# A change to a kernel

A Trainium2 kernel in Tile for eight cores. Each change is traced through the code before it is run; then its result is given, and at the end why.

## The inputs

From the reference program:

~~~python
D_MODEL = 1024
BATCH = 1
SEQ = 512
DEPTH = 1
ATT_PATTERNS = ((128, 1), (512, 4), (2048, 16))
ATT_GROUPS = len(ATT_PATTERNS)
ATT_HEADS = 8
ATT_HEAD_DIM = 64
ATT_WIDTH = ATT_HEADS * ATT_HEAD_DIM
ATT_BLOCK = 128
RWKV_WIDTH = D_MODEL
RWKV_HEAD_DIM = 64
RWKV_HEADS = RWKV_WIDTH // RWKV_HEAD_DIM
DECAY_LORA = 64
AAA_LORA = 64
GATE_LORA = 160
D_FF = 2816
CONV_WIDTH = 3
N_BRANCHES = 2
ATT_IN = ATT_GROUPS * 3 * ATT_WIDTH
RWKV_IN = 3 * RWKV_WIDTH + DECAY_LORA + AAA_LORA + GATE_LORA
GATE_IN = N_BRANCHES * D_MODEL
N_IN = ATT_IN + RWKV_IN + GATE_IN
RMS_EPS = 1e-6
GN_EPS = 64e-5
kernel_name = 'hybrid_dilated_attn_rwkv7_convffn_adaln'
_drawn_inputs = setup_float32
def setup_float32(seed: int = 0) -> dict:
    key = jax.random.key(0)
    ks = iter(jax.random.split(key, 32))
    f32 = jnp.float32
    L, D, C = DEPTH, D_MODEL, RWKV_WIDTH
    def nrm(shape, scale):
        return jax.random.normal(next(ks), shape, f32) * scale
    ramp = (jnp.arange(C, dtype=f32) / (C - 1)) ** 0.85
    inputs = {}
    inputs['x'] = nrm((BATCH, SEQ, D), 1.0)
    inputs['c'] = nrm((BATCH, D), 1.0)
    inputs['w_ada'] = nrm((L, D, 6 * D), 0.3 * D ** -0.5)
    inputs['b_ada'] = nrm((L, 6 * D), 0.02)
    inputs['norm1_w'] = 1.0 + nrm((L, D), 0.05)
    inputs['w_in'] = nrm((L, D, N_IN), D ** -0.5)
    inputs['b_gate'] = nrm((L, GATE_IN), 0.1)
    inputs['mu_shift'] = jax.random.uniform(next(ks), (L, RWKV_IN), f32)
    inputs['w0'] = -6.5 + 5.0 * ramp + nrm((L, C), 0.1)
    inputs['w2'] = nrm((L, DECAY_LORA, C), 0.1 * DECAY_LORA ** -0.5)
    inputs['a0'] = nrm((L, C), 0.1)
    inputs['a2'] = nrm((L, AAA_LORA, C), AAA_LORA ** -0.5)
    inputs['g2'] = nrm((L, GATE_LORA, C), GATE_LORA ** -0.5)
    inputs['k_k'] = 0.85 + nrm((L, C), 0.05)
    inputs['k_a'] = 1.0 + nrm((L, C), 0.05)
    inputs['r_k'] = nrm((L, RWKV_HEADS, RWKV_HEAD_DIM), 0.1)
    inputs['lnx_w'] = 1.0 + nrm((L, C), 0.05)
    inputs['lnx_b'] = nrm((L, C), 0.02)
    inputs['w_att_out'] = nrm((L, ATT_WIDTH, D), ATT_WIDTH ** -0.5)
    inputs['w_rwkv_out'] = nrm((L, C, D), C ** -0.5)
    inputs['w_o'] = nrm((L, D, D), D ** -0.5)
    inputs['norm2_w'] = 1.0 + nrm((L, D), 0.05)
    inputs['w_up'] = nrm((L, D, 2 * D_FF), D ** -0.5)
    inputs['conv_w'] = nrm((L, CONV_WIDTH, 2 * D_FF), CONV_WIDTH ** -0.5)
    inputs['conv_b'] = nrm((L, 2 * D_FF), 0.02)
    inputs['w_down'] = nrm((L, D_FF, D), D_FF ** -0.5)
    inputs['norm_f_w'] = 1.0 + nrm((D,), 0.05)
    return inputs
def setup_float32(seed=0):
    import zlib
    import numpy as np
    out = dict(_drawn_inputs(seed))
    spreads = {}
    factors = {'b_ada': 3.007,
     'norm1_w': 5.862,
     'b_gate': 8.0,
     'w2': 64.0,
     'a0': 8.0,
     'k_k': 200.0,
     'k_a': 7.638,
     'lnx_w': 200.0,
     'lnx_b': 200.0,
     'norm2_w': 29.544,
     'conv_b': 64.0,
     'w0': 6.216}
    for name, (base, spread) in spreads.items():
        noise = np.random.default_rng([zlib.crc32(name.encode()), seed]).standard_normal(out[name].shape)
        drawn = base * np.exp(spread * noise) if base else spread * noise
        out[name] = __import__('jax').numpy.asarray(drawn.astype(out[name].dtype))
    for name, factor in factors.items():
        out[name] = (out[name] * factor).astype(out[name].dtype)
    return out
def setup_inputs():
    return {k: jnp.asarray(v).astype(jnp.bfloat16) for k, v in setup_float32(0).items()}
~~~

## The kernel

This version passes the check below. Parts that the changes do not touch are left out, as marked.

~~~python
import concourse.bass as bass
from concourse import mybir
from concourse.libnrt import ArmIdentity
from concourse.replica_groups import get_dma_mask_from_physical
BF = mybir.dt.bfloat16
F32 = mybir.dt.float32
AF = mybir.ActivationFunctionType
ALU = mybir.AluOpType
AX = mybir.AxisListType
PSUM = bass.MemoryType.PSUM
GROUPS = [list(range(8))]
ALL = ("core_a", "core_b", "hbm")
ATT_IN = 4608
LOW = ATT_IN + 3072
GATE = LOW + 288
NEG = -1.0e9
ARMS = [ArmIdentity(k, n=512) for k in range(512)]
CORE = {(a.node_id_4, a.logical): a.pa for a in ARMS}
def input_shard_spec():
    s = {n: (None, ALL) for n in ("w0", "a0", "k_k", "k_a", "lnx_w", "lnx_b", "b_gate")}
    s["r_k"] = (None, ALL, None)
    s["w2"] = (None, None, ALL)
    s["a2"] = (None, None, ALL)
    s["g2"] = (None, None, ALL)
    s["w_down"] = (None, ALL, None)
    return s
def kernel(tc, ins, outs):
# ... lines 28 to 30 left out
    V, S, P, T = nc.vector, nc.scalar, nc.gpsimd, nc.tensor
    mm = T.matmul
    def after(b, a):
        tc.add_manual_dep(b.ins, a.ins.name, mybir.DependencyInfo(mybir.DependencyClass.NoSync, mybir.DependencyReason.DATA), reason="engine order")
    def bc(ap, axis, n):
        a = ap.unsqueeze(axis)
        shp = list(a.shape)
        shp[axis] = n
        return a.to_broadcast(shp)
    with tc.sbuf_pool(name="sb", bufs=1) as sb, tc.tile_pool(name="wk", bufs=2) as wk, \
            tc.tile_pool(name="psa", bufs=4, space=PSUM) as psa, \
            tc.tile_pool(name="psr", bufs=4, space=PSUM) as psr:
        def pA():
            return psa.tile([128, 512], F32, name="pa", tag="pa")
        def pR():
            return psr.tile([128, 512], F32, name="pr", tag="pr")
        w_in = ins["w_in"]
        ident = sb.tile([128, 128], BF, name="ident")
        P.memset(ident[:], 0.0)
        P.affine_select(out=ident[:], in_=ident[:], compare_op=ALU.not_equal, fill=1.0, base=0, pattern=[[-1, 128]], channel_multiplier=1)
        mhalf = sb.tile([128, 4], F32, name="mhalf")
        P.memset(mhalf[:], -0.5)
        pw_ = psa.tile([128, 512], F32, name="pa", tag="pa")
        rowc = sb.tile([8, 128], BF, name="rowc")
        nc.sync.dma_start(out=rowc[:], in_=ins["c"][0].rearrange("(t p) -> t p", p=128))
        wad1 = sb.tile([128, 8, 256], BF, name="wad1", tag="wad1")
        nc.sync.dma_start(out=wad1[:], in_=ins["w_ada"][0, :, bass.ds(pid * 256, 256)].rearrange("(k p) c -> p k c", p=128))
        xt = sb.tile([128, 4, 1024], BF, name="xt", tag="xt")
# ... lines 59 to 61 left out
        rowA = sb.tile([64, 128], BF, name="rowA")
# ... lines 63 to 65 left out
        rowB = sb.tile([10, 128], BF, name="rowB")
        rowD = sb.tile([5, 128], BF, name="rowD")
# ... lines 68 to 71 left out
        def wtile(name, n):
            return sb.tile([128, 8, n], BF, name=name, tag=name)
        def wload(t, col, n, dyn):
            off = (pid * dyn + col) if dyn else col
            return nc.sync.dma_start(out=t[:], in_=w_in[0, :, bass.ds(off, n)].rearrange("(k p) c -> p k c", p=128))
        wlo = wtile("wlo", 288)
# ... lines 78 to 84 left out
        w2a2 = sb.tile([128, 128], BF, name="w2a2")
        g2 = sb.tile([128, 2, 128], BF, name="g2")
        wat = sb.tile([128, 8, 9, 64], BF, name="wat", tag="wat")
        wg_ = wtile("wgt", 256)
        wad2 = sb.tile([128, 8, 512], BF, name="wad2", tag="wad2")
        xo = sb.tile([64, 1024], BF, name="xo")
        wao = sb.tile([64, 8, 1024], BF, name="wao", tag="wao")
        wro = sb.tile([128, 8, 1024], BF, name="wro")
        def late_loads():
            i_wk = wload(wk_, ATT_IN + 1024, 128, 128)
            def ld(**k):
                after(nc.sync.dma_start(**k), i_wk)
# ... lines 97 to 112 left out
        dmy = sb.tile([128, 1], F32, name="dmy")
        V.memset(dmy[:], 0.0)
        S.activation(dmy[:], dmy[:], AF.Tanh)
        ptc = psr.tile([128, 8], BF, name="pr", tag="pr")
        i_ptc = T.transpose(ptc[:], rowc[:], ident[0:8, 0:8])
        for i in range(11):
            i_warm = mm(pw_[:].rearrange("p (a b) -> p a b", b=128), ident[:], bc(ident[:], 1, 4), start=True, stop=True)
            after(i_warm, i_ptc)
        crow = sb.tile([128, 8], BF, name="crow")
        i_crow = V.tensor_copy(crow[:], ptc[:])
        pins = {}
        def ada(wt, n, nm, stream=None, gate=None):
# ... lines 125 to 129 left out
            mine = sb.tile([128, n], F32, name=nm + "m")
            i_mine = V.tensor_copy(mine[:], ps[:, 0:n])
            every = sb.tile([128, 8, n], F32, name=nm + "e")
            with tc.collective(replica_groups=GROUPS, shared_outs=[every[:]], sems=1, stream=stream) as cc:
                (rs,) = cc.sems
                inc = cc.remote_dma_broadcast_einops(every[:], mine[:], remote_sem=rs, repeat="R p f -> S p R f")
                if gate is not None:
                    i_gate = P.tensor_copy(gate, mine[:, 0:1])
                    pins.update(mine=i_mine, gate=i_gate)
# ... lines 139 to 142 left out
        def ldl(**k):
            after(nc.sync.dma_start(**k), i_wro)
        ptA = psr.tile([128, 64], BF, name="pr", tag="pr")
        T.transpose(ptA[:], rowA[:], ident[0:64, 0:64])
        colA = sb.tile([128, 64], F32, name="colA")
        after(V.tensor_copy(colA[:], ptA[:]), pins["mine"])
# ... lines 149 to 151 left out
        ada1 = sb.tile([128, 16], F32, name="ada1")
        V.tensor_tensor(ada1[:], ad1[:].rearrange("p r f -> p (r f)"), bada[:, 0:16], op=ALU.add)
        sh1 = ada1[:, 0:8]
        s1 = sb.tile([128, 8], F32, name="s1")
        i_s1 = V.scalar_tensor_tensor(s1[:], ada1[:, 8:16], 1.0, n1w, ALU.add, ALU.mult)
        ss = sb.tile([128, 5], F32, name="ss")
        rs1 = sb.tile([128, 4], F32, name="rs1")
        xn = sb.tile([128, 4, 1024], BF, name="xn", tag="xn")
        def sq_act(a, c0, c1, o):
            j = wk.tile([128, 1024], BF, name="junk", tag="th")
            return S.activation(j[:, c0:c1], xt[:, a, c0:c1], AF.Square, accum_out=ss[:, o:o + 1])
        def sq_dve(a, c0, c1, o):
            j = wk.tile([128, 1024], BF, name="junk", tag="th")
            return V.scalar_tensor_tensor(j[:, c0:c1], xt[:, a, c0:c1], 1.0, xt[:, a, c0:c1], ALU.mult, ALU.mult, accum_out=ss[:, o:o + 1])
        def rsq(a, n):
            c = slice(a, a + n)
            V.tensor_scalar(ss[:, c], ss[:, c], 1.0 / 1024, 1e-6, op0=ALU.mult, op1=ALU.add)
            return P.tensor_tensor(rs1[:, c], ss[:, c], mhalf[:, 0:n], op=ALU.pow)
        hTp = sb.tile([128, 8, 520], BF, name="hT", tag="hT")
        V.memset(hTp[:, :, 7:8], 0.0)
        hT = hTp[:, :, 8:520]
        pts = [[psa.tile([128, 4, 256], BF, name="pa", tag="pa") for _ in range(2)] for _ in range(2)]
        def flip(a):
            i = V.tensor_scalar(xn[:, a, :], xt[:, a, :], rs1[:, a:a + 1], None, op0=ALU.mult)
            for kk in range(8):
                T.transpose(pts[a // 2][kk // 4][:, kk % 4, 128 * (a % 2):128 * (a % 2) + 128], xn[:, a, 128 * kk:128 * kk + 128], ident[:])
            for c in range(2 if a < 3 else 0):
                mm(pw_[:], ident[:], xn[:, a, 512 * c:512 * c + 512], start=True, stop=True)
            return i
        sq_act(0, 0, 1024, 0)
# ... lines 182 to 197 left out
        for hf in range(2):
            for kk in range(8):
                src = pts[hf][kk // 4][:, kk % 4, :]
                dst = hT[:, kk, 256 * hf:256 * hf + 256]
                if kk in (1, 4, 6):
                    S.activation(dst, src, AF.Identity, scale=s1[:, kk:kk + 1], bias=sh1[:, kk:kk + 1])
                else:
                    i_ev = V.tensor_scalar(dst, src, s1[:, kk:kk + 1], sh1[:, kk:kk + 1], op0=ALU.mult, op1=ALU.add)
        class Later:
            def __getattr__(self, n):
                f = getattr(nc.gpsimd, n)
                def g(*a, **k):
                    i = f(*a, **k)
                    after(i, i_rs)
                    return i
                return g
        P = Later()
        for i, n in ((0, "lnx_w"), (1, "lnx_b")):
            P.dma_start(out=rowD[i:i + 1, :], in_=ins[n][0].rearrange("(t p) -> t p", p=128))
        P.dma_start(out=rowD[2:3, :], in_=ins["r_k"][0].rearrange("h e -> (h e)").rearrange("(t p) -> t p", p=128))
        P.dma_start(out=rowD[3:5, :], in_=ins["b_gate"][0].rearrange("(t p) -> t p", p=128))
        gneps = sb.tile([128, 3], F32, name="gneps")
# ... lines 220 to 222 left out
        bones = sb.tile([128, 128], BF, name="bones")
# ... lines 224 to 226 left out
        ones = sb.tile([128, 128], BF, name="ones")
        P.memset(ones[:], 1.0)
        i64 = sb.tile([128, 64], BF, name="i64")
        after(V.tensor_tensor(i64[:], ident[:, 0:64], ident[:, 64:128], op=ALU.add), i_ev)
        nident = sb.tile([128, 128], BF, name="nident")
        P.tensor_scalar(nident[:], ident[:], -1.0, None, op0=ALU.mult)
        cmat = sb.tile([128, 128], BF, name="cmat")
        after(V.scalar_tensor_tensor(cmat[:], bones[:], -1.0 / 64, ident[:], ALU.mult, ALU.add), i_ev)
        def sel(t, pat, base, cm, fill, op=ALU.is_ge):
            P.affine_select(out=t, in_=t, compare_op=op, fill=fill, base=base, pattern=pat, channel_multiplier=cm)
        mNU = sb.tile([128, 64], BF, name="mNU")
        mNL = sb.tile([128, 64], BF, name="mNL")
        mIU = sb.tile([128, 64], BF, name="mIU")
# ... lines 240 to 247 left out
        lv1 = sb.tile([128, 64], BF, name="lv1")
        lvt = {}
        for b in (1, 1, 2, 4, 8, 16, 32):
            n = 64 // b
            m2 = wk.tile([128, 128], BF, name="m2", tag="m2")
            P.memset(m2[:], 0.0)
            tr = b > 1 or 1 in lvt or lvt.get(0)
            lo = b if tr else 0
            v = m2[:].rearrange("p (n r) -> p n r", r=2 * b)[:, :, lo:lo + b]
            P.memset(v, 1.0)
            sel(v, [[-2 * b, n], [0, b]], lo - b, 1, 0.0)
            sel(v, [[2 * b, n], [0, b]], 2 * b - 1 - lo, -1, 0.0)
            if not tr:
                P.tensor_tensor(lv1[:], m2[:, 0:64], m2[:, 64:128], op=ALU.add)
                lvt[0] = True
                continue
            m = sb.tile([128, 64], BF, name=f"lvt{b}")
            P.tensor_tensor(m[:], m2[:, 0:64], m2[:, 64:128], op=ALU.add)
            lvt[b] = m
        nlv1 = sb.tile([128, 64], BF, name="nlv1")
        P.tensor_scalar(nlv1[:], lv1[:], -1.0, None, op0=ALU.mult)
        mC = sb.tile([128, 128], BF, name="mC")
        mCt = sb.tile([128, 128], BF, name="mCt")
        mB = sb.tile([128, 128], BF, name="mB")
        mBt = sb.tile([128, 128], BF, name="mBt")
# ... lines 273 to 276 left out
        e4 = sb.tile([4, 128], BF, name="e4")
        P.memset(e4[:], 0.0)
        sel(e4[:].rearrange("p (n r) -> p n r", r=4), [[0, 32], [-1, 4]], 0, 1, 1.0, ALU.not_equal)
        scm = sb.tile([128, 8, 64], BF, name="scm")
        P.memset(scm[:], 1.0)
        P.memset(scm[:, :, 0:1], 0.0)
        P = nc.gpsimd
        ptB = psr.tile([128, 16], BF, name="pr", tag="pr")
        T.transpose(ptB[:, 0:10], rowB[:], ident[0:10, 0:10])
        pvf = sb.tile([128, 10], F32, name="colB")
        after(V.tensor_copy(pvf[:], ptB[:, 0:10]), i_ev)
        mu = pvf[:, 4:10]
        omu = sb.tile([128, 6], F32, name="omu")
        V.tensor_scalar(omu[:], mu, -1.0, 1.0, op0=ALU.mult, op1=ALU.add)
        hw0 = sb.tile([128, 5], F32, name="hw0")
# ... lines 292 to 295 left out
        def proj(ps, w, M):
            for k in range(8):
                mm(ps[0:M, :], w(k), hT[:, k, :], start=(k == 0), stop=(k == 7))
        def shifted(w, M, i, nm):
            ps = (pA if i > 3 else pR)()
            proj(ps, w, M)
            z = sb.tile([128, 512], BF, name=nm)
            S.activation(z[0:M, :], ps[0:M, :], AF.Identity, scale=omu[0:M, i:i + 1])
            V.scalar_tensor_tensor(z[0:M, 1:512], ps[0:M, 0:511], mu[0:M, i:i + 1], z[0:M, 1:512], ALU.mult, ALU.add)
            return z
        zwa = shifted(lambda k: wlo[:, k, 0:128], 128, 3, "zwa")
        S.activation(zwa[0:64, :], zwa[0:64, :], AF.Tanh)
        zk = shifted(lambda k: wk_[:, k, :], 128, 1, "zk")
        sq = sb.tile([128, 512], BF, name="sq")
        S.activation(sq[:], zk[:], AF.Square, scale=pvf[:, 2:3])
        pw = pR()
        mm(pw[:], w2a2[0:64, :], zwa[0:64, :], start=True, stop=True)
        pa_ = pR()
        mm(pa_[:], w2a2[64:128, :], zwa[64:128, :], start=True, stop=True)
        pn = pR()
        mm(pn[:], bones[:], sq[:], start=True, stop=True)
        zgs = sb.tile([128, 2, 64], BF, name="zgs")
        zga = sb.tile([128, 8, 2, 64], BF, name="zga")
# ... lines 319 to 325 left out
            S.activation(z, ps[0:M, 1:65], AF.Identity, scale=omu[0:M, 4 + j:5 + j])
            V.scalar_tensor_tensor(z, ps[0:M, 0:64], mu[0:M, 4 + j:5 + j], z, ALU.mult, ALU.add)
            i_zg.append(S.activation(z, z, AF.Tanh, scale=0.5))
            V.tensor_scalar(z, z, 0.5, 0.5, op0=ALU.mult, op1=ALU.add)
        with tc.collective(replica_groups=GROUPS, shared_outs=[zga[:]], sems=1, stream="side") as cc:
            (rs,) = cc.sems
            inc = cc.remote_dma_broadcast_einops(zga[:], zgs[:], remote_sem=rs, repeat="R p j f -> S p R j f")
            cc.wait_inc(rs, inc, acquire=[zga[:]])
        thw = sb.tile([128, 512], F32, name="thw", tag="thw")
        S.activation(thw[:], pw[:], AF.Tanh, scale=0.5, bias=hw0[:, 0:1])
        tha = sb.tile([128, 512], BF, name="tha")
        i_tha = S.activation(tha[:], pa_[:], AF.Tanh, scale=0.5, bias=hw0[:, 1:2])
        i_tab = S.preload_act_table_set("natural_log_exp_and_others")
        after(i_tab, i_tha)
        for i in i_zg:
            after(i_tab, i)
        CD = -0.5 * 0.6065306597126334
        V.tensor_scalar(thw[:], thw[:], CD, CD, op0=ALU.mult, op1=ALU.add)
        L = sb.tile([128, 512], F32, name="L", tag="L")
        V.tensor_tensor_scan(L[:], scm[:].rearrange("p a b -> p (a b)"), thw[:], 0.0, ALU.mult, ALU.add)
        rn = sb.tile([128, 512], F32, name="rn", tag="rn")
        after(S.activation(rn[:], pn[:], AF.Ln, bias=gneps[:, 2:3]), i_tab)
        i_rn = S.activation(rn[:], rn[:], AF.Exp, scale=-0.5)
        kn = sb.tile([128, 512], BF, name="kn", tag="kn")
        V.scalar_tensor_tensor(kn[:], rn[:], 1.0e12, zk[:], ALU.min, ALU.mult)
        zr = shifted(lambda k: wr_[:, k, :], 128, 0, "zr")
        zv = shifted(lambda k: wv_[:, k, :], 128, 2, "zv")
        eL = sb.tile([128, 8, 65], F32, name="eL")
        P.memset(eL[:, :, 0:1], 1.0)
        i_eL = S.activation(eL[:, :, 1:65], L[:].rearrange("p (a b) -> p a b", a=8), AF.Exp)
        after(i_eL, i_rn)
        emL = sb.tile([128, 512], BF, name="emL")
        S.activation(emL[:], L[:], AF.Exp, scale=-1.0)
        kmod = sb.tile([128, 512], BF, name="kmod")
        V.tensor_scalar(kmod[:], tha[:], hw0[:, 2:3], hw0[:, 3:4], op0=ALU.mult, op1=ALU.add)
        V.tensor_tensor(kmod[:], kmod[:], zk[:], op=ALU.mult)
        asg = sb.tile([128, 512], BF, name="asg", tag="asg")
        V.tensor_scalar(asg[:], tha[:], hw0[:, 4:5], hw0[:, 4:5], op0=ALU.mult, op1=ALU.add)
        def c8(t):
            return t[:].rearrange("p (a b) -> p a b", a=8)
        at = sb.tile([128, 8, 64], BF, name="at", tag="at")
        bt = sb.tile([128, 8, 64], BF, name="bt", tag="bt")
        kt = sb.tile([128, 8, 64], BF, name="kt", tag="kt")
        P.tensor_tensor(kt[:], c8(kmod), c8(emL), op=ALU.mult)
        rt = sb.tile([128, 8, 64], BF, name="rt", tag="rt")
        V.scalar_tensor_tensor(at[:], c8(kn), pvf[:, 2:3], eL[:, :, 0:64], ALU.mult, ALU.mult)
        V.tensor_tensor(asg[:], asg[:], kn[:], op=ALU.mult)
        V.tensor_tensor(bt[:], c8(asg), c8(emL), op=ALU.mult)
        P.tensor_tensor(rt[:], c8(zr), eL[:, :, 1:65], op=ALU.mult)
        ptD = psr.tile([128, 8], BF, name="pr", tag="pr")
        T.transpose(ptD[:, 0:5], rowD[:], ident[0:5, 0:5])
        colD = sb.tile([128, 5], F32, name="colD")
        V.tensor_copy(colD[:], ptD[:, 0:5])
        hbg = sb.tile([128, 2], F32, name="hbg")
        V.tensor_scalar(hbg[:], colD[:, 3:5], 0.5, None, op0=ALU.mult)
        rk = sb.tile([128, 512], BF, name="rk")
        P.tensor_tensor(rk[:], zr[:], kmod[:], op=ALU.mult)
        bonr = sb.tile([128, 128], BF, name="bonr")
        P.tensor_scalar(bonr[:], bones[:], colD[:, 2:3], None, op0=ALU.mult)
        HR = [slice(0, 64), slice(64, 128)]
        def pair(dst, lhs, rhs, cs=range(8), start=True, stop=True):
            for c in cs:
                for h in range(2):
                    r = HR[h]
                    mm(dst(r, c), lhs(r, c), rhs(r, c), start=start, stop=stop)
        def g3(t):
            return lambda r, c: t[r, c, :]
        HC = [(range(0, 4), slice(0, 4)), (range(4, 8), slice(4, 8))]
        i64b = bc(i64[:], 1, 4)
        def half():
            ps = pR()
            return ps[:, 0:256].rearrange("p (a b) -> p a b", b=64)
        def big(nm, w=64):
            return sb.tile([128, 8, w], BF, name=nm)
        N = big("Nu")
        Tm = [wk.tile([128, 8, 64], BF, name="Tm", tag="Tm")]
        Qm = [wk.tile([128, 8, 64], BF, name="Qm", tag="Qm")]
        Nb = {2: big("N2")}
        for i in range(2):
            t = wk.tile([128, 2, 8, 64], BF, name=f"Nb{i}", tag=f"cf{i}")
            Nb[4 << (2 * i)], Nb[8 << (2 * i)] = t[:, 0], t[:, 1]
        for cs, cl in HC:
            o = cs[0]
            p3 = half()
            pair(lambda r, c: p3[r, c - o, :], g3(bt), g3(at), cs)
            V.tensor_tensor(N[:, cl, :], p3, bc(mNU[:], 1, 4), op=ALU.mult)
            d3 = half()
            pair(lambda r, c: d3[r, c - o, :], g3(at), g3(bt), cs)
            V.tensor_tensor(Tm[0][:, cl, :], d3, bc(nlv1[:], 1, 4), op=ALU.mult)
            V.tensor_tensor(Tm[0][:, cl, :], Tm[0][:, cl, :], i64b, op=ALU.add)
            V.tensor_tensor(Nb[2][:, cl, :], N[:, cl, :], bc(lvt[2][:], 1, 4), op=ALU.mult)
            V.tensor_tensor(Qm[0][:, cl, :], N[:, cl, :], bc(lvt[1][:], 1, 4), op=ALU.mult)
            V.tensor_tensor(Qm[0][:, cl, :], Qm[0][:, cl, :], i64b, op=ALU.add)
        for b in (4, 8, 16, 32):
            P.tensor_tensor(Nb[b], N[:], bc(lvt[b][:], 1, 8), op=ALU.mult)
        def copied(dst, src, on):
            if on == 0:
                S.activation(dst, src, AF.Copy)
            else:
                V.tensor_copy(dst, src)
        qa = sb.tile([128, 3, 512], BF, name="qa", tag="qa")
        ka = sb.tile([128, 3, 512], BF, name="ka", tag="ka")
        P.memset(ka[64:65, :, :], 1.0)
        for g in range(3):
            ps = pA()
            proj(ps, lambda k: wat[:, k, 2 * g:2 * g + 2, :], 128)
            S.activation(qa[0:64, g, :], ps[0:64, :], AF.Copy, scale=0.125)
            S.activation(ka[0:64, g, :], ps[64:128, :], AF.Copy)
        va = sb.tile([128, 12, 128], BF, name="va", tag="va")
        P.memset(va[:, :, 64:128], 1.0)
        def gsl(ap2, g, i):
            if g == 0:
                return ap2[:, 128 * i:128 * i + 128]
            return ap2.rearrange("p (a r) -> p r a", r=4)[:, i, :]
        vch = sb.tile([128, 2, 512], BF, name="vch")
        for j, M in ((0, 128), (1, 64)):
            ps = pA()
            proj(ps, lambda k: wat[:, k, 6 + 2 * j:6 + 2 * j + M // 64, :], M)
            S.activation(vch[0:M, j, :], ps[0:M, :], AF.Copy)
        pva = psa.tile([128, 12, 64], BF, name="pa", tag="pa")
        for i in range(4):
            T.transpose(pva[:, i, :], gsl(vch[0:64, 1, :], 0, i), ident[0:64, 0:64])
            T.transpose(pva[:, 4 + 2 * i:6 + 2 * i, :].rearrange("p a b -> p (a b)"), gsl(vch[:, 0, :], 1, i), ident[:])
        V.tensor_copy(va[:, :, 0:64], pva[:])
        pe4 = pA()
        mm(pe4[:, 0:128], e4[:], e4[:], start=True, stop=True)
        V.tensor_scalar(mB[:], pe4[:, 0:128], -NEG, NEG, op0=ALU.mult, op1=ALU.add)
        V.tensor_tensor(mBt[:], mB[:], mCt[:], op=ALU.min)
        V.tensor_tensor(mB[:], mB[:], mC[:], op=ALU.min)
        tiles = [[(0, i, i) for i in range(4)], [(0, i, i - 1) for i in range(1, 4)],
                 [(1, i, i) for i in range(4)], [(2, i, i) for i in range(4)]]
        def scores(ti, tl, tm):
            ps = pA()
            n = len(tl)
            m = ((mCt, mC), (mC, mCt))[ti == 1] if ti < 3 else (mBt, mB)
            mm(ps[:, 0:128 * n].rearrange("p (a b) -> p a b", b=128), ident[:], bc(m[0 if tm else 1][:], 1, n), start=True, stop=False)
            for j, (g, i, kk) in enumerate(tl):
                K = 65 if tm else 64
                q_, k_ = gsl(qa[0:K, g, :], g, i), gsl(ka[0:K, g, :], g, kk)
                mm(ps[:, 128 * j:128 * j + 128], k_ if tm else q_, q_ if tm else k_, start=False, stop=(j == n - 1))
            return ps
        aT = big("aT", 128)
        bT = big("bT")
        kT = big("kT")
        vT = big("vT")
        AkT = big("AkT")
        AbR = big("AbR")
        AkR = big("AkR")
        zv3 = c8(zv)
        def c3(ps):
            return ps[:].rearrange("p (a b) -> p a b", b=64)
        def transposed(dst, src, scale=1.0):
            ps = psr.tile([128, 8, 64], BF, name="pr", tag="pr")
            for c in range(8):
                for h in range(2):
                    r = HR[h]
                    T.transpose(ps[r, c, :], src[r, c, :], ident[r, r])
            S.activation(dst, ps[:], AF.Copy, scale=scale)
        def masked(t, l, r, m):
            p3 = c3(pR())
            pair(lambda q, c: p3[q, c, :], g3(l), g3(r))
            S.activation(t[:], p3, AF.Copy)
            P.tensor_tensor(t[:], t[:], bc(m[:], 1, 8), op=ALU.mult)
        def side2():
            pv = c3(pR())
            pair(lambda r, c: pv[r, c, :], g3(zv3), lambda r, c: cmat[r, r])
            S.activation(vT[:], pv, AF.Copy)
            masked(AkT, kt, at, mNU)
        def side4():
            transposed(aT[:, :, 0:64], at, -1.0)
            transposed(bT[:], bt)
        def side8():
            transposed(kT[:], kt)
            masked(AbR, bt, rt, mIU)
        def side16():
            masked(AkR, kt, rt, mIU)
            z3 = c3(pR())
            pair(lambda r, c: z3[r, c, :], g3(AkT), g3(vT))
            S.activation(aT[:, :, 64:128], z3, AF.Copy)
        mx = sb.tile([128, 16], BF, name="mx")
        mrow = sb.tile([128, 512], BF, name="mrow")
        def rowmax():
            for ti, tl in enumerate(tiles):
                ps = scores(ti, tl, False)
                n = len(tl)
                V.tensor_reduce(mx[:, 4 * ti + 4 - n:4 * ti + 4], ps[:, 0:128 * n].rearrange("p (a b) -> p a b", b=128), axis=AX.X, op=ALU.max)
            V.tensor_tensor(mx[:, 1:4], mx[:, 1:4], mx[:, 5:8], op=ALU.max)
            V.tensor_tensor(mx[:, 8:12], mx[:, 8:12], mx[:, 12:16], op=ALU.max)
            prow = [pA() for _ in range(2)]
            for g, c0 in ((0, 0), (1, 8)):
                for i in range(4):
                    mm(gsl(prow[g][64:65, :], g, i), mx[:, c0 + i:c0 + i + 1], nident[:], start=True, stop=True)
            S.activation(mrow[64:65, :], prow[0][64:65, :], AF.Copy)
            for g in range(3):
                (V.tensor_tensor(qa[64:65, 0, :], prow[1][64:65, :], mrow[64:65, :], op=ALU.min) if g == 0
                 else P.tensor_copy(qa[64:65, g, :], qa[64:65, 0, :]))
        def attend():
            po = pA()
            for ti, tl in enumerate(tiles):
                ps = scores(ti, tl, True)
                n = len(tl)
                p = sb.tile([128, 4, 128], BF, name=f"pT{ti}")
                S.activation(p[:, 0:n, :], ps[:, 0:128 * n].rearrange("p (a b) -> p a b", b=128), AF.Exp)
                for j, (g, i, kk) in enumerate(tl):
                    mm(gsl(po[:], g, i), va[:, kk if g == 0 else 3 + g + 2 * kk, :], p[:, j, :], start=(ti == 0 and j == 0), stop=(ti == 3 and j == 3))
            return po
        def xstep(b):
            X = wk.tile([128, 8, 64], BF, name="X", tag="X")
            for hf, (cs, cl) in enumerate(HC):
                o = cs[0]
                x3 = half()
                pair(lambda r, c: x3[r, c - o, :], g3(Nb[b]), g3(Tm[-1]), cs)
                copied(X[:, cl, :], x3, hf)
            return X
        X = xstep(2)
        for b in (2, 4, 8, 16, 32):
            T0, Q0 = Tm[-1], Qm[-1]
            Tn = wk.tile([128, 8, 64], BF, name="Tm", tag="Tm")
            Qn = wk.tile([128, 8, 64], BF, name="Qm", tag="Qm")
            if b < 32:
                for hf, (cs, cl) in enumerate(HC):
                    o = cs[0]
                    t3 = half()
                    pair(lambda r, c: t3[r, c - o, :], g3(Q0), g3(X), cs)
                    V.tensor_tensor(Tn[:, cl, :], t3, T0[:, cl, :], op=ALU.add)
            for hf, (cs, cl) in enumerate(HC):
                o = cs[0]
                q3 = half()
                for c in cs:
                    for h in range(2):
                        r = HR[h]
                        mm(q3[r, c - o, :], X[r, c, :], Q0[r, c, :], start=True, stop=False)
                        mm(q3[r, c - o, :], ident[r, r], Q0[r, c, :], start=False, stop=True)
                copied(Qn[:, cl, :], q3, hf)
            Tm.append(Tn)
            Qm.append(Qn)
            if b < 32:
                X = xstep(2 * b)
                (side2, side4, side8, side16)[(2, 4, 8, 16).index(b)]()
            if b == 8:
                rowmax()
            if b == 64:
                po = attend()
        Qf = Qm[-1]
        pgt = pA()
        pg3 = pgt[:].rearrange("p (r f) -> p r f", r=8)
        mm(pg3, g2[:, 0, :], zga[:, :, 0, :], start=True, stop=False)
        mm(pg3, g2[0:32, 1, :], zga[0:32, :, 1, :], start=False, stop=True)
        gsb = sb.tile([128, 512], BF, name="gsb")
        S.activation(gsb[:], pgt[:], AF.Copy)
        gsw = sb.tile([128, 512], BF, name="gsw", tag="asg")
        S.activation(gsw[:], pgt[:], AF.Copy, scale=colD[:, 0:1])
        pb = pA()
        mm(pb[:], bonr[:], rk[:], start=True, stop=True)
        bon = sb.tile([128, 512], BF, name="bon")
        V.tensor_tensor(bon[:], pb[:], zv[:], op=ALU.mult)
        V.scalar_tensor_tensor(bon[:], bon[:], colD[:, 1:2], gsb[:], ALU.add, ALU.mult)
        UW = sb.tile([128, 8, 128], BF, name="UW", tag="UW")
        U = lambda r, c: UW[r, c, 0:64]
        W = lambda r, c: UW[r, c, 64:128]
        MT = big("MT")
        RT = big("RT")
        Sb = big("Sb")
        GP = sb.tile([128, 8, 64], F32, name="GP")
        ys = []
        for hf, (cs, cl) in enumerate(HC):
            o = cs[0]
            pu = pR()
            u3 = pu[:].rearrange("p (a b) -> p a b", b=128)
            pair(lambda r, c: u3[r, c - o, :], g3(Qf), g3(aT), cs)
            copied(UW[:, cl, 64:128], u3[:, :, 64:128], 1)
            copied(UW[:, cl, 0:64], u3[:, :, 0:64], 0)
            G3 = half()
            for c in cs:
                for h in range(2):
                    r = HR[h]
                    mm(G3[r, c - o, :], bT[r, c, :], W(r, c), start=True, stop=False)
                    mm(G3[r, c - o, :], kT[r, c, :], vT[r, c, :], start=False, stop=True)
            V.tensor_tensor(GP[:, cl, :], G3, eL[:, cl, 64:65].to_broadcast([128, 4, 64]), op=ALU.mult)
            m3 = half()
            pair(lambda r, c: m3[r, c - o, :], U, g3(bT), cs)
            V.tensor_tensor(MT[:, cl, :], m3, i64b, op=ALU.add)
            r3 = half()
            for c in cs:
                for h in range(2):
                    r = HR[h]
                    mm(r3[r, c - o, :], U(r, c), AbR[r, c, :], start=True, stop=False)
                    mm(r3[r, c - o, :], ident[r, r], rt[r, c, :], start=False, stop=True)
            S.activation(RT[:, cl, :], r3, AF.Copy)
        V.tensor_copy(Sb[:, 1, :], GP[:, 0, :])
        for hf, (cs, cl) in enumerate(HC):
            o = cs[0]
            for c in cs:
                if c in (0, 7):
                    continue
                C3 = pR()
                for h in range(2):
                    r = HR[h]
                    mm(C3[r, 0:64], MT[r, c, :], Sb[r, c, :], start=True, stop=True)
                V.scalar_tensor_tensor(Sb[:, c + 1, :], C3[:, 0:64], eL[:, c, 64:65], GP[:, c, :], ALU.mult, ALU.add)
            y3 = half()
            for c in cs:
                for h in range(2):
                    r = HR[h]
                    mm(y3[r, c - o, :], W(r, c), AbR[r, c, :], start=(c == o), stop=False)
                    mm(y3[r, c - o, :], vT[r, c, :], AkR[r, c, :], start=False, stop=False)
            for c in cs:
                for h in range(2):
                    r = HR[h]
                    if c > 0:
                        mm(y3[r, c - o, :], Sb[r, c, :], RT[r, c, :], start=False, stop=(c == cs[-1]))
            ys.append(y3)
        po = attend()
        def a2a(dst, src, pat, stream=None):
            with tc.collective(replica_groups=GROUPS, shared_outs=[dst], sems=1, stream=stream) as cc:
                (rs,) = cc.sems
                inc = cc.remote_dma_broadcast_einops(dst, src, remote_sem=rs, rearrange=pat)
                cc.wait_inc(rs, inc, acquire=[dst])
        orw = sb.tile([128, 512], BF, name="orw")
        rst = sb.tile([128, 512], F32, name="rst", tag="rn")
        ysq = sb.tile([128, 512], BF, name="ysq")
        yg = sb.tile([128, 512], F32, name="yg", tag="L")
        for hf in range(2):
            t = slice(256 * hf, 256 * hf + 256)
            yf = ys[hf].rearrange("p a b -> p (a b)")
            S.activation(ysq[:, t], yf, AF.Square)
            pvr = pR()
            mm(pvr[:, 0:256], bones[:], ysq[:, t], start=True, stop=True)
            V.tensor_tensor(yg[:, t], yf, gsw[:, t], op=ALU.mult)
            S.activation(rst[:, t], pvr[:, 0:256], AF.Ln, scale=1.0 / 64, bias=gneps[:, 0:1])
            i_gn = S.activation(rst[:, t], rst[:, t], AF.Exp, scale=-0.5)
            V.tensor_tensor(yg[:, t], yg[:, t], rst[:, t], op=ALU.mult)
            V.tensor_tensor(orw[:, t], yg[:, t], bon[:, t], op=ALU.add)
        den = sb.tile([64, 512], F32, name="den")
        S.activation(den[:], po[64:128, :], AF.Ln)
        i_den = S.activation(den[:], den[:], AF.Exp, scale=-1.0)
        oat = sb.tile([64, 512], BF, name="oat")
        V.tensor_tensor(oat[:], po[0:64, :], den[:], op=ALU.mult)
        oar = sb.tile([64, 8, 64], BF, name="oar")
        a2a(oar[:], oat[:].rearrange("p (s f) -> p s f", s=8), "R p S f -> S p R f", "side")
        gts = sb.tile([128, 8, 2, 64], BF, name="gts")
        gtr = sb.tile([128, 8, 2, 64], BF, name="gtr")
        for t in range(2):
            ps = pA()
            proj(ps, lambda k: wg_[:, k, 128 * t:128 * t + 128], 128)
            i_gts = S.activation(gts[:, :, t, :], ps[:].rearrange("p (s f) -> p s f", s=8), AF.Tanh, scale=0.5, bias=hbg[:, t:t + 1])
            after(i_gts, i_gn)
            after(i_gts, i_den)
        a2a(gtr[:], gts[:], "R p S t f -> S p R t f", "side")
        ad2 = ada(wad2, 4, "ad2", "side")
        ada2 = sb.tile([128, 32], F32, name="ada2")
        V.tensor_tensor(ada2[:], ad2[:].rearrange("p r f -> p (r f)"), bada[:, 16:48], op=ALU.add)
        gt1h = sb.tile([128, 8], F32, name="gt1h")
        V.tensor_scalar(gt1h[:], ada2[:, 0:8], 0.5, None, op0=ALU.mult)
        sh2 = ada2[:, 8:16]
        s2 = sb.tile([128, 8], F32, name="s2")
        V.scalar_tensor_tensor(s2[:], ada2[:, 16:24], 1.0, n2w, ALU.add, ALU.mult)
        gt2 = ada2[:, 24:32]
        i_tab2 = S.preload_act_table_set("natural_log_exp_and_others")
        after(i_tab2, i_gts)
        wo = []
        for q in range(4):
            wo.append(sb.tile([128, 2, 1024], BF, name=f"wo{q}", tag=("wad1", "wgt", "wlo", "wo3")[q]))
            ldl(out=wo[q][:], in_=ins["w_o"][0, 256 * q:256 * q + 256, :].rearrange("(k p) c -> p k c", p=128))
        wup = sb.tile([128, 8, 2, 352], BF, name="wup", tag="wat")
        for hf in range(2):
            ldl(out=wup[:, :, hf, :], in_=ins["w_up"][0, :, bass.ds(pid * 352 + hf * 2816, 352)].rearrange("(k p) c -> p k c", p=128))
        wdn = sb.tile([128, 3, 1024], BF, name="wdn", tag="xn")
        ldl(out=wdn[:, 0:2, :], in_=ins["w_down"][0, 0:256, :].rearrange("(k p) c -> p k c", p=128))
        ldl(out=wdn[0:96, 2, :], in_=ins["w_down"][0, 256:352, :])
        rowC = sb.tile([24, 128], BF, name="rowC")
        V.memset(rowC[:], 0.0)
        for hf in range(2):
# ... lines 699 to 705 left out
        nfb = sb.tile([64, 1024], BF, name="nfb")
        ldl(out=nfb[:], in_=ins["norm_f_w"][:].partition_broadcast(64))
        xoT = sb.tile([128, 8, 64], F32, name="xoT")
        pt = psa.tile([128, 8, 64], BF, name="pa", tag="pa")
        for k in range(8):
            T.transpose(pt[:, k, :], xo[:, 128 * k:128 * k + 128], ident[0:64, 0:64])
        V.tensor_copy(xoT[:], pt[:])
        orr = sb.tile([128, 8, 64], BF, name="orr")
# ... lines 714 to 720 left out
        za = sb.tile([128, 8, 64], BF, name="za", tag="at")
        V.scalar_tensor_tensor(za[:], gflat[:, 0:8, :], 1.0, ya3, ALU.add, ALU.mult)
        fa = sb.tile([64, 2, 7, 512], BF, name="fa", tag="wao")
        P.memset(fa[:], 0.0)
        zz = sb.tile([128, 8, 64], BF, name="zz", tag="bt")
        pw2 = pR()
        w3 = c3(pw2)
        for hf in range(2):
# ... lines 729 to 736 left out
        for hf in range(2):
            for d in range(8):
                for k in range(4 * hf, 4 * hf + 4):
                    mm(w3[:, d, :], wo[k // 2][:, k % 2, 128 * d:128 * d + 128], zz[:, k, :], start=(k == 0 and d == 0), stop=(k == 7 and d == 7))
        x2 = sb.tile([128, 8, 64], F32, name="x2", tag="thw")
        x2s = sb.tile([128, 8, 64], BF, name="x2s", tag="kt")
        xs = sb.tile([128, 8, 64], F32, name="xs", tag="L")
        pn2 = pR()
        for hf in range(2):
            dl = slice(4 * hf, 4 * hf + 4)
            V.tensor_tensor(x2[:, dl, :], w3[:, dl, :], bc(gt1h[:, dl], 2, 64), op=ALU.mult)
            V.tensor_tensor(x2[:, dl, :], x2[:, dl, :], xoT[:, dl, :], op=ALU.add)
            S.activation(x2s[:, dl, :], x2[:, dl, :], AF.Square)
            for k in range(4 * hf, 4 * hf + 4):
                mm(pn2[:, 0:64], ones[:], x2s[:, k, :], start=(k == 0), stop=(k == 7))
            V.tensor_tensor(xs[:, dl, :], x2[:, dl, :], bc(s2[:, dl], 2, 64), op=ALU.mult)
        r2 = sb.tile([128, 64], F32, name="r2")
        after(S.activation(r2[:], pn2[:, 0:64], AF.Ln, scale=1.0 / 1024, bias=gneps[:, 1:2]), i_tab2)
        i_r2 = S.activation(r2[:], r2[:], AF.Exp, scale=-0.5)
        after(S.preload_act_table_set("silu_and_others"), i_r2)
        h2 = sb.tile([128, 8, 64], BF, name="h2")
        for hf in range(2):
            dl = slice(4 * hf, 4 * hf + 4)
            V.tensor_tensor(xs[:, dl, :], xs[:, dl, :], bc(r2[:], 1, 4), op=ALU.mult)
            V.tensor_tensor(h2[:, dl, :], xs[:, dl, :], bc(sh2[:, dl], 2, 64), op=ALU.add)
        pdm = pA()
        for i in range(8):
            mm(pdm[:, 0:256], ident[:], h2[:, 0:4, :].rearrange("p a b -> p (a b)"), start=True, stop=True)
        h2a = sb.tile([128, 2, 8, 4, 64], BF, name="h2a", tag="xt")
        with tc.collective(replica_groups=GROUPS, shared_outs=[h2a[:]], sems=2) as cc:
# ... lines 767 to 770 left out
        x2h = sb.tile([128, 8, 64], BF, name="x2h", tag="rt")
        x2l = sb.tile([128, 8, 64], BF, name="x2l", tag="kn")
# ... lines 773 to 775 left out
        for d in range(8):
            o = pf[d // 4][0:64, 128 * (d % 4):128 * (d % 4) + 128]
            mm(o, x2h[:, d, :], ident[:], start=(d % 4 == 0), stop=False)
            mm(o, x2l[:, d, :], ident[:], start=False, stop=False)
        ptC = psr.tile([128, 24], BF, name="pr", tag="pr")
        T.transpose(ptC[:], rowC[:], ident[0:24, 0:24])
        cv = sb.tile([128, 24], F32, name="cv")
        V.tensor_copy(cv[:, 0:12], ptC[:, 0:12])
        V.tensor_copy(cv[:, 12:24], ptC[:, 12:24])
        def cvp(hf, m, j):
            return 12 * hf + (8 + j if m == 2 else 6 + m if j == 3 else 2 * j + m)
        MS = [128, 128, 96]
        act = sb.tile([128, 3, 512], BF, name="act", tag="va")
        ths, cfs = {}, {}
        def gated(m):
            M = MS[m]
            V.tensor_tensor(act[0:M, m, :], ths[m][0:M, :], cfs[m][0:M, :], op=ALU.mult)
        def up(ps, m, hf, kh):
            M = MS[m]
            for k in range(4 * kh, 4 * kh + 4):
                mm(ps[0:M, :].rearrange("p (r f) -> p r f", r=8), wup[:, k, hf, 128 * m:128 * m + M], h2a[:, kh, :, k % 4, :], start=(k == 0), stop=(k == 7))
        pus = [pA(), pA()]
        for hf in range(2):
            up(pus[hf], 0, hf, 0)
        for m in range(3):
            M = MS[m]
            for hf in range(2):
                if m > 0:
                    ps = pA()
                    up(ps, m, hf, 0)
                else:
                    ps = pus[hf]
                up(ps, m, hf, 1)
                cf = wk.tile([128, 512], F32, name=f"cf{hf}", tag=f"cf{hf}")
                w_ = lambda j: cv[0:M, cvp(hf, m, j):cvp(hf, m, j) + 1]
                S.activation(cf[0:M, :], ps[0:M, :], AF.Identity, scale=w_(2), bias=w_(3))
                if m == 2:
                    V.scalar_tensor_tensor(cf[0:M, 1:512], ps[0:M, 0:511], w_(1), cf[0:M, 1:512], ALU.mult, ALU.add)
                else:
                    t1 = wk.tile([128, 512], F32, name="t1", tag="th")
# ... lines 816 to 818 left out
                if hf == 0:
                    th = sb.tile([128, 512], F32, name="tg", tag=("qa", "ka")[m % 2])
                    S.activation(th[0:M, :], cf[0:M, :], AF.Silu)
                    ths[m] = th
                    if m > 0:
                        gated(m - 1)
                else:
                    cfs[m] = cf
        gated(2)
        fsb = sb.tile([128, 2, 8, 4, 64], BF, name="fsb", tag="wad2")
        frb = sb.tile([128, 2, 8, 4, 64], BF, name="frb", tag="hT")
        pds = [pA() for _ in range(4)] + [pR() for _ in range(2)]
        for d in range(6):
            for m in range(2):
                mm(pds[d][:], wdn[:, m, 128 * d:128 * d + 128], act[:, m, :], start=(m == 0), stop=False)
        for hf in range(2):
            fs = fsb[:, hf]
            fr = frb[:, hf]
            for d4 in range(4):
                d = 4 * hf + d4
                if d >= 6:
                    pds.append(pA())
                    for m in range(2):
                        mm(pds[d][:], wdn[:, m, 128 * d:128 * d + 128], act[:, m, :], start=(m == 0), stop=False)
                mm(pds[d][:], wdn[0:96, 2, 128 * d:128 * d + 128], act[0:96, 2, :], start=False, stop=True)
                src = pds[d][:].rearrange("p (s f) -> p s f", s=8)
                if d % 2 == 0:
                    S.activation(fs[:, :, d4, :], src, AF.Identity, scale=gt2[:, d:d + 1])
                else:
                    V.tensor_scalar(fs[:, :, d4, :], src, gt2[:, d:d + 1], None, op0=ALU.mult)
        with tc.collective(replica_groups=GROUPS, shared_outs=[frb[:]], sems=2) as cc:
# ... lines 850 to 853 left out
        for hf in range(2):
            for d4 in range(4):
                o = pf[hf][0:64, 128 * d4:128 * d4 + 128]
                for r in range(8):
                    mm(o, frb[:, hf, r, d4, :], ident[:], start=False, stop=(r == 7 and d4 == 3))
        sf = sb.tile([64, 4], F32, name="sf")
        for hf in range(2):
            j = wk.tile([64, 512], BF, name="junkf", tag="X")
# ... lines 862 to 864 left out
        fo = sb.tile([64, 1024], BF, name="fo", tag="UW")
        V.scalar_tensor_tensor(fo[:, 0:512], pf[0][0:64, :], sf[:, 3:4], nfb[:, 0:512], ALU.mult, ALU.mult)
        pn1 = sb.tile([64, 512], F32, name="pn1", tag="rn")
# ... lines 868 to 870 left out
        with tc.collective(replica_groups=GROUPS, shared_outs=[fa[:]], sems=2) as cc:
            for arm in tc.SwitchCoreId([mybir.EngineType.Pool]):
# ... lines 873 to 875 left out
                if rank == 0:
                    cc.wait_entry_barrier(synchronizes=[fa[:]])
                    for hf in range(2):
                        cc.wait_inc(cc.sems[hf], sum(bin(w).count("1") for w in ways), acquire=[fa[:, hf]])
                else:
                    for hf in range(2):
                        cc.remote_dma(fa[:, hf, rank - 1, :], fo[:, 512 * hf:512 * hf + 512], remote_sem=cc.sems[hf], pid=chip[0].pnc, routing_id=chip[0].rid, dma_engine_mask=ways[rank - 1])
        for hf in range(2):
            nc.sync.dma_start(out=out[0, 0:64, 512 * hf:512 * hf + 512], in_=fo[:, 512 * hf:512 * hf + 512])
        for hf in range(2):
            nc.sync.dma_start(out=out[0, 64:512].rearrange("(r p) d -> p r d", p=64)[:, :, 512 * hf:512 * hf + 512], in_=fa[:, hf])
~~~

## The check

Each version is built for the chip and then run in the instruction-level simulator with its race detector on. The run must end, and the outputs must be finite and agree with the reference within bounds. A version can fail by a data race, a semaphore race, a deadlock, NaN or inf, wrong values, a read of memory that it has not written, or a refusal by the build. The simulator fills memory that was never written with NaN and refuses most reads of bytes that still belong to an earlier tile. Tile gives a tile its slot at its first write; tiles of one tag take their slots in the order in which the code first writes them, while other ready work may be reordered; a deadlock over slots is found when the kernel is built.

## Change 1, to the kernel above

~~~diff
--- before.py
+++ after.py
@@ -458,11 +458,13 @@
             ps = pA()
             n = len(tl)
             m = ((mCt, mC), (mC, mCt))[ti == 1] if ti < 3 else (mBt, mB)
-            mm(ps[:, 0:128 * n].rearrange("p (a b) -> p a b", b=128), ident[:], bc(m[0 if tm else 1][:], 1, n), start=True, stop=False)
+            masked_here = not tm or ti == 3
+            if masked_here:
+                mm(ps[:, 0:128 * n].rearrange("p (a b) -> p a b", b=128), ident[:], bc(m[0 if tm else 1][:], 1, n), start=True, stop=False)
             for j, (g, i, kk) in enumerate(tl):
                 K = 65 if tm else 64
                 q_, k_ = gsl(qa[0:K, g, :], g, i), gsl(ka[0:K, g, :], g, kk)
-                mm(ps[:, 128 * j:128 * j + 128], k_ if tm else q_, q_ if tm else k_, start=False, stop=(j == n - 1))
+                mm(ps[:, 128 * j:128 * j + 128], k_ if tm else q_, q_ if tm else k_, start=(j == 0 and not masked_here), stop=(j == n - 1))
             return ps
         aT = big("aT", 128)
         bT = big("bT")
@@ -526,6 +528,9 @@
                 n = len(tl)
                 p = sb.tile([128, 4, 128], BF, name=f"pT{ti}")
                 S.activation(p[:, 0:n, :], ps[:, 0:128 * n].rearrange("p (a b) -> p a b", b=128), AF.Exp)
+                if ti < 3:
+                    d = -1 if ti == 1 else 1
+                    P.affine_select(out=p[:, 0:n, :], in_=p[:, 0:n, :], compare_op=ALU.is_ge, fill=0.0, base=0, pattern=[[0, n], [d, 128]], channel_multiplier=-d)
                 for j, (g, i, kk) in enumerate(tl):
                     mm(gsl(po[:], g, i), va[:, kk if g == 0 else 3 + g + 2 * kk, :], p[:, j, :], start=(ti == 0 and j == 0), stop=(ti == 3 and j == 3))
             return po
~~~

### Trace

1. Hunk one, `scores`: the mask matmul over `ps[:, 0:128 * n]` now runs only for `masked_here = not tm or ti == 3`, and otherwise the j = 0 score matmul takes `start=True`. It touches one `pa` bank per call. Hunk two, `attend`: for ti 0, 1, 2 a Pool `affine_select` runs in place on `p[:, 0:n, :]`, SBUF bf16, between the Exp and the value matmuls. No tag, semaphore or tile size changes.

2. Are the accumulate flags sound without the mask matmul? With ti = 0, n = 4, j = 0 writes columns 0:128 with start, clearing the bits of the whole 2 KiB bank on all four quadrants. Then j = 1, 2 and 3 write columns 128:512 without start; their bits are clear, so they overwrite. The Trainium skill describes this idiom in PSUM: only the first matmul issued in the bank carries the flag, over disjoint columns, and matmuls start and complete in program order. With ti = 1, n = 3, columns 384:512 stay unwritten, and both the Exp and the select stop at `128 * n`. For ti = 3 and for `rowmax`, `masked_here` is true and j = 0 has start False, as before. The flags hold.

3. Is the select's polarity right? With tm, `mm(..., k_, q_)` puts key p on the partitions and query f on the free axis. For ti 0 and 2, d = 1 and the value is f − p: p = 0 keeps every query, p = 64 keeps f ≥ 64, p = 127 keeps only f = 127. That is causal with the diagonal. For ti = 1, d = −1 and the value is p − f, keeping key p ≥ query f. The old mask there was `mC`, the transposed orientation of ti = 0's `mCt`, which fits the select's opposite direction; the filling of `mC` and `mCt` is left out. The pattern `[[0, n], [d, 128]]` matches [128, n, 128].

4. Is the Pool operand legal and ordered? `p` is `sb.tile([128, 4, 128], BF, ...)`, in SBUF, not PSUM. At `attend`, `P = nc.gpsimd` has been restored, so no Later edge applies. The Exp writes `p`, the select reads and writes it, and the matmuls `p[:, j, :]` read it; these are tracked tile accesses, and Tile supplies the waits. The three `pT{ti}` tiles are distinct, and no Pool neighbour reads another core's fresh partitions of them. That closes the race question.

5. What now enters the Exp? Before, hidden entries carried about NEG = −1e9 and exponentiated to 0. Now they carry the raw score plus row 64's −max. `rowmax` still calls `scores(ti, tl, False)`, which is masked, so the maximum covers only visible keys. Nothing bounds a hidden score by it. Can the difference pass about 88.7, where the fp32 exponential overflows?

6. Magnitudes: `norm1_w` is multiplied by 5.862 and `s1` by (1 + scale), so `hT` has rms near 6. `w_in` has scale D^-0.5, so q and k entries have std near 6. The score is 0.125 × a sum of 64 products: std about 0.125 × 8 × 36 = 36.

7. First trip, position 0: groups 0, 1 and 2 each show one visible key, so the combined maximum is the largest of three draws, about 0.85 × 36 = 31. The hidden keys in ti = 0 and ti = 2 number 127 each; the largest of 254 is about 2.8 × 36 = 100. The typical exponent is near 70, with a spread of about 30. Positions 0 to 7 repeat this with few visible keys, over eight heads: some 64 trials, each with roughly a ten to twenty percent chance of passing 88.7. Some overflow is very likely. A middle trip, position 300, has over a hundred visible keys, so its maximum is near 90 and the excess is small; the last, position 511, is alike. The danger sits in the first queries.

8. Does the overflow reach the output? The select substitutes `fill=0.0`; it does not multiply, so no inf × 0 arises, and the value matmuls and the `den` logarithm see finite numbers. But the Activation's own result in `p` holds inf before the select, in bf16, which has fp32's exponent range. The Trainium skill does not say what Exp gives for a large finite input; an IEEE exponential gives inf.

9. Weighing: flags, polarity, ordering and legality close. What remains is the unmasked exponent, bounded by no line; it makes inf on the way for the earliest queries with these inputs, although the later select would hide it from the output. The forecast is a failure on inf at the Exp in `attend`; a pass would need either tamer draws or a check that looks only at outputs.

Verdict before the run: it produces NaN or inf (chance of passing: 32 in 100).

### Result

The version produced NaN or inf.

~~~text
concourse.bass_interp.WorkerFailure: Worker process crashed during simulation: 2 (exit code 1), 6 (exit code 1), 7 (exit code 1)
Worker 2 raised bass_rust.NonfiniteError: dt.float32@pa_1475_set:[[512, 128], [1, 512]]_acted has 1 nonfinite elements, 0.00152587890625%
(The other workers' errors are in this exception's `raised`, and on stderr.)
~~~

## Trying a fix

Steps 5 and 7 found it: the one nonfinite element of `pa_1475`, 1 of 128 × 512, fits the Exp in `attend` for a four-block `ti` 0 or 2. A repair must bound hidden exponents before Exp and leave visible ones, at most slightly above 0, alone.

~~~diff
--- before.py
+++ after.py
@@ -528,4 +528,6 @@
                 n = len(tl)
                 p = sb.tile([128, 4, 128], BF, name=f"pT{ti}")
+                if ti < 3:
+                    V.tensor_scalar(ps[:, 0:128 * n], ps[:, 0:128 * n], 60.0, None, op0=ALU.min)
                 S.activation(p[:, 0:n, :], ps[:, 0:128 * n].rearrange("p (a b) -> p a b", b=128), AF.Exp)
                 if ti < 3:
~~~

Exp of at most 60 is about 1.1e26, finite in fp32 and bf16, and the select then writes 0 over hidden entries. Visible scores lie below their row maximum apart from bf16 rounding, so 60 never cuts them. The clamp adds no tile or bank and covers only written columns, in fp32, after the last matmul of that bank. The remaining risk is a second fault behind the first: the select's polarity against the left-out fills of `mC` and `mCt`, which looks right. Chance of passing: 90 in 100.

The patched version passed the check.

The run confirms that with the exponents bounded at 60 the change passes, so the select's polarity agrees with the left-out masks; the patched version was not run on a chip. It cures the fault and keeps the change: three mask matmuls stay out of `attend`. It adds one Vector pass before each of three Exps. It removes the inf between the Exp and the select; what the select hands on is the same with or without the clamp, since hidden entries become 0 either way. An unmasked maximum in `rowmax` would also bound the exponents, but could underflow visible entries.

## Why change 1 failed

The rule that decides the case is arithmetic from the code: a subtracted maximum bounds only the entries it was taken over, and `rowmax` takes it over masked scores, so over visible keys alone. Before the change the mask matmul protected these lines by adding about −1e9 to each hidden score before the Exp. That intermediate results are checked comes from the message.

On a chip only the checker objects: the select puts `fill=0.0` over each hidden entry before the matmuls read `p`, and visible entries are bounded by the maximum (not run).

The trace in hindsight. The forecast was right, and steps 5 to 7 decided it. Recounted, 0.125 × 8 × 36 is 36, and query 0 has 127 hidden keys in each of `ti` 0 and 2, as stated. For the simulator, the first result settles step 8's open doubt, whether Exp gives a nonfinite value for a large finite input, and step 9's, whether a value that the select later replaces is still reported. It also fits step 7's view that some of the eight heads overflow: workers 2, 6 and 7 are named as crashed, though only worker 2's error is printed. The odds in step 7 were a guess. Step 3 left the filling of `mC` and `mCt` open; the pass of the patched version, which keeps the select, bears its polarity out. No second fault showed.

To carry over. When a mask moves from before an exponential to after it, check that the subtracted maximum also covers the entries no longer masked, or clamp the exponent; otherwise the exponential itself can overflow, even if a later select discards the value.
